# A change to a kernel

A Trainium2 kernel in raw Bass. Each change is traced through the code before it is run; then its result is given, and at the end why.

## The inputs

From the reference program:

~~~python
D_MODEL = 1024
BATCH = 1
SEQ = 256
DEPTH = 2
N_MIXERS = 2
N_META = 16
RMS_EPS = 1e-6
RET_HEADS = 4
RET_QK_DIM = D_MODEL // RET_HEADS
RET_V_DIM = 2 * D_MODEL // RET_HEADS
RET_CHUNK = 128
ROPE_BASE = 10000.0
LRU_WIDTH = D_MODEL
LRU_BLOCKS = 4
LRU_BLOCK_W = LRU_WIDTH // LRU_BLOCKS
LRU_C = 8.0
LRU_CONV_W = 4
LRU_CONV_LEFT = 2
FFN_HIDDEN = 3 * D_MODEL
FFN_CONV_W = 3
FFN_CONV_LEFT = 1
N_RET = (DEPTH + 1) // 2
N_LRU = DEPTH // 2
kernel_name = "hybrid_retention_rglru_convffn_encoder"
_drawn_inputs = setup_inputs
def setup_inputs(seed: int = 0) -> dict:
    key = jax.random.key(seed)
    ks = jax.random.split(key, 20)
    D, R, F, NB, bw = D_MODEL, LRU_WIDTH, FFN_HIDDEN, LRU_BLOCKS, LRU_BLOCK_W
    nrm = jax.random.normal
    a0 = jax.random.uniform(ks[12], (N_LRU, 2, R), jnp.float32, 0.9, 0.999)
    p = a0 ** (1.0 / LRU_C)
    lam = jnp.log(p) - jnp.log1p(-p)
    return {
        "x": nrm(ks[0], (BATCH, SEQ, D), jnp.float32),
        "meta_tokens": nrm(ks[1], (N_META, D), jnp.float32),
        "norm_gains": 1.0 + 0.05 * nrm(ks[2], (DEPTH, 4, D), jnp.float32),
        "ret_w_in": nrm(ks[3], (N_RET, D, 6 * D), jnp.float32) * D ** -0.5,
        "ret_w_out": nrm(ks[4], (N_RET, 2 * D, D), jnp.float32) * (2 * D) ** -0.5,
        "lru_w_in": nrm(ks[5], (N_LRU, D, 2 * R), jnp.float32) * D ** -0.5,
        "lru_conv_w": nrm(ks[6], (N_LRU, LRU_CONV_W, R), jnp.float32) * LRU_CONV_W ** -0.5,
        "lru_conv_b": 0.01 * nrm(ks[7], (N_LRU, R), jnp.float32),
        "lru_w_a": nrm(ks[8], (N_LRU, 2, NB, bw, bw), jnp.float32) * bw ** -0.5,
        "lru_b_a": 0.01 * nrm(ks[9], (N_LRU, 2, R), jnp.float32),
        "lru_w_i": nrm(ks[10], (N_LRU, 2, NB, bw, bw), jnp.float32) * bw ** -0.5,
        "lru_b_i": 0.01 * nrm(ks[11], (N_LRU, 2, R), jnp.float32),
        "lru_lambda": lam,
        "lru_w_out": nrm(ks[13], (N_LRU, R, D), jnp.float32) * R ** -0.5,
        "ffn_w_in": nrm(ks[14], (DEPTH, D, 2 * F), jnp.float32) * D ** -0.5,
        "ffn_conv_w": nrm(ks[15], (DEPTH, FFN_CONV_W, 2 * F), jnp.float32) * FFN_CONV_W ** -0.5,
        "ffn_conv_b": 0.01 * nrm(ks[16], (DEPTH, 2 * F), jnp.float32),
        "ffn_w_out": nrm(ks[17], (DEPTH, F, D), jnp.float32) * F ** -0.5,
    }
def setup_inputs(seed=0):
    import zlib
    import numpy as np
    out = dict(_drawn_inputs(seed))
    spreads = {}
    factors = {'lru_b_a': 45.412, 'lru_b_i': 27.139, 'ffn_conv_b': 3.056}
    for name, (base, spread) in spreads.items():
        noise = np.random.default_rng([zlib.crc32(name.encode()), seed]).standard_normal(out[name].shape)
        drawn = base * np.exp(spread * noise) if base else spread * noise
        out[name] = __import__('jax').numpy.asarray(drawn.astype(out[name].dtype))
    for name, factor in factors.items():
        out[name] = (out[name] * factor).astype(out[name].dtype)
    return out
~~~

## The kernel

This version passes the check below. Parts that the changes do not touch are left out, as marked.

~~~python
from contextlib import ExitStack
import concourse.bass as bass
from concourse import mybir
import numpy as np
F32 = mybir.dt.float32
F16 = mybir.dt.float16
ALU = mybir.AluOpType
ACTF = mybir.ActivationFunctionType
AX_X = mybir.AxisListType.X
P = 128
BANK = 512
EPS = 1e-6
W_SCALE = 2.0 ** 6
A_SCALE = 2.0 ** 4
UNSCALE = 1.0 / (W_SCALE * A_SCALE)
D = 1024
SEQ = 256
META = 16
T = SEQ + META
DT = D // P
HEADS = 4
FFN = 3 * D
FT = FFN // P
# ... lines 24 to 29 left out
KC = 8
CW = 512
SUB = 4
RET_IN = [3 * h for h in range(HEADS)]
RET_OUT = 3 * HEADS
FFN_CHUNKS = 2 * FFN // CW
FFN_OUT_K = FFN // (KC * P)
# ... lines 37 to 42 left out
FFN1_OUT = FFN1_IN + FFN_CHUNKS
CHUNKS = FFN1_OUT + 2 * FFN_OUT_K
# ... lines 45 to 51 left out
def used(c, q=SUB - 1):
    return SUB * RANK[c] + q + 1
# ... lines 54 to 73 left out
def build(nc, tokens, gain_cols, gains, lru_pars, ffn_pars, ret_w_in, ret_w_out, lru_w_in, lru_w_a, lru_w_i, lru_w_out,
          ffn_w_in, ffn_w_out, ident, rope, decay, out):
    ctx = ExitStack()
    with ctx:
        def sb(name, shape, dt=F32):
            return ctx.enter_context(nc.sbuf_tensor(name, shape, dt))
        def sem(name):
            return ctx.enter_context(nc.semaphore(name))
# ... lines 82 to 90 left out
        y_hi = sb("y_hi", [P, FT, T], F16)
        y_lo = sb("y_lo", [P, FT, T], F16)
# ... lines 93 to 99 left out
        eps_sb = sb("eps_sb", [P, 1])
# ... lines 101 to 107 left out
        fin_s = sb("fin_s", [P, 8, 2])
# ... lines 109 to 138 left out
        R_HI, R_LO = 32, 64
# ... lines 140 to 171 left out
        g_row = mT.rearrange("p a b -> p (a b)")[:, 0:D]
        fin = sq.rearrange("p a b -> p (a b)")[:, 0:2 * D].rearrange("p (a b) -> p a b", b=D)
        fin_sq = work[:, 0:BANK]
        ps = ctx.enter_context(nc.psum_tensor("ps", [P, 8, BANK], F32))
        X, Y = 0, 4
        GATE_SET = [X, Y, X, Y, Y, X, Y, X]
        STAT = X
        STAT_IN = Y + 3
        H_ROW = [X + 2, X + 3, Y + 2, Y + 3]
# ... lines 181 to 183 left out
        LC, LB, LBA, LBI, LL = 0, 32, 40, 56, 72
# ... lines 185 to 200 left out
        w_used = sem("w_used")
# ... lines 202 to 257 left out
        xlo_made = sem("xlo_made")
        gates_up = sem("gates_up")
        r_out = sem("r_out")
        exps = sem("exps")
        rates = sem("rates")
        q_made = sem("q_made")
        a_made = sem("a_made")
        root = sem("root")
        scanned = sem("scanned")
        gt_out = sem("gt_out")
        gt_gelu = sem("gt_gelu")
        ly_raw = sem("ly_raw")
        hrow_up = sem("hrow_up")
# ... lines 271 to 277 stand in the diff
        dve_step = sem("dve_step")
        pool_step = sem("pool_step")
        def landed(c):
            gates = sum(g <= c and g % 2 == c % 2 for g in (GW0, GW1))
            return 32 * (c // 2 + 1) + 32 * gates
        def flat(w, c, q):
            return w[c % 2][:, 2 * q:2 * q + 2, :].rearrange("p a b -> p (a b)")
        def part(low, c, q):
            if c in elsewhere:
                return elsewhere[c][low][:, 2 * CW * q:2 * CW * (q + 1)]
            return (w_hi, w_lo)[low][RING_RANK[c] % 2][:, 2 * q:2 * q + 2, :].rearrange("p a b -> p (a b)")
        def weights(c):
            if c in elsewhere:
                return [v.rearrange("p (k n) -> p k n", n=CW) for v in elsewhere[c]]
            return w_hi[RING_RANK[c] % 2], w_lo[RING_RANK[c] % 2]
        block = ctx.enter_context(nc.Block())
        @block.sync
        def _(sp):
            def load(c, pieces, i=0, halves=(0, 1)):
                s = c % 2
                for half in halves:
                    if c >= 2:
                        sp.wait_ge(wlo_made, SUB * (c - 2) + 2 * half + 2 + 2 * SUB * i)
# ... lines 301 to 303 left out
            def rows(w, k0, half):
                k = k0 + half * KC // 2
                return w.rearrange("(k p) n -> p k n", p=P)[:, k:k + KC // 2, :]
            def half_slot(c, half):
                return stage[c % 2][:, half * KC // 2:(half + 1) * KC // 2, :]
# ... lines 309 to 325 left out
            def first_rows(k0, n):
                return [(stage[0][:, k0:k0 + n, side * 2 * P:(side + 1) * 2 * P],
                         wi.rearrange("(k p) n -> p k n", p=P)[:, k0:k0 + n, side * D:side * D + 2 * P]) for side in range(2)]
            def load_tokens(n):
                dt, count = TOKEN_LOADS[n]
                sp.dma_start(hT[:, dt:dt + count, :], tokens[:, dt:dt + count, :]).then_inc(x_landed[n], 16)
# ... lines 332 to 337 left out
            for h in range(HEADS):
                if h:
                    load_pair(RET_IN[h], wi, h * 2 * P, D + h * 2 * P)
                load_plain(RET_IN[h] + 1, wi, 0, 2 * D + h * HEAD_V)
# ... lines 342 to 347 left out
                load_plain(RET_IN[h] + 2, wi, 0, 4 * D + h * HEAD_V)
            for n, (half, kg) in enumerate(RET_OUT_ORDER):
                load_plain(RET_OUT + n, wo, kg * KC, half * CW)
# ... lines 351 to 376 left out
            sp.dma_start(g_row, gains[1, 3, :].partition_broadcast(P)).then_inc(g_row_landed, 16)
            for b in range(4):
                sp.wait_ge(fin_out, b + 1)
                tt, half = b // 2, b % 2
                sp.dma_start(out[0, tt * P:(tt + 1) * P, half * BANK:(half + 1) * BANK],
                             fin[:, tt, half * BANK:(half + 1) * BANK]).then_inc(stored, 16)
            sp.wait_ge(stored, 64)
        @block.scalar
        def _(act):
            def prep(c, q, i=0):
# ... lines 387 to 392 left out
                elif c == GT0:
                    act.wait_ge(w_used, used(ffn_out(0, 2 * FFN_OUT_K - 2)))
                elif c == XR1:
                    act.wait_ge(w_used, used(FFN0_IN + 1))
                elif c == FFN1_IN + 1:
                    act.wait_ge(w_used, used(XR1))
                elif c == LRU_OUT + 1:
                    act.wait_ge(gates_up, 8)
                elif c >= 2 and c not in elsewhere:
                    act.wait_ge(w_used, freed(c, q) + 2 * SUB * i)
                act.activation(part(0, c, q), flat(stage, c, q), ACTF.Copy, scale=W_SCALE).then_inc(whi_made, 1)
            def estimate(bank, t0, up, n_up, n):
# ... lines 405 to 407 left out
                act.activation(rs0[:, t0:T], ps[:, bank, t0:T], ACTF.Abs_reciprocal_sqrt,
                               bias=eps_sb[:, 0:1]).then_inc(rs_est, 1)
            def load_estimate_table():
                act.activation(est_warm[:], eps_sb[:], ACTF.Abs_reciprocal_sqrt)
            def high(i, dt, t0):
                act.activation(a_hi[:, dt, t0:T], hT[:, dt, t0:T], ACTF.Copy,
                               scale=gain(2 * i, dt)).then_inc(ahi_made, 1)
            def norm_input(i, t0, weights_after=()):
                for n, dt in enumerate(JOIN_ORDER):
                    act.wait_ge(h_new, (i - 1) * DT + n + 1)
                    high(i, dt, t0)
                    act.activation(sq[:, dt, t0:T], hT[:, dt, t0:T], ACTF.Square).then_inc(h_sq, 1)
                    if n in weights_after:
                        prep(FFN1_IN + 1, weights_after.index(n))
            def norm_tokens():
                for dt in range(DT):
                    act.wait_ge(x_landed[TOKEN_LOAD_OF[dt]], 16)
                    high(0, dt, 0)
                    if dt < 2:
                        act.wait_ge(first_landed[dt], 32)
                        act.activation(w_hi[0][:, dt, :], stage[0][:, dt, :], ACTF.Copy,
                                       scale=W_SCALE).then_inc(whi_made if dt else first_high, 1)
                    elif dt % 2:
                        prep(0, dt // 2)
                    if dt % 2:
                        act.activation(sq[:, dt - 1:dt + 1, :], hT[:, dt - 1:dt + 1, :],
                                       ACTF.Square).then_inc(h_sq, 2)
            def estimate_input(i, t0):
                estimate(STAT_IN, t0, ms_up, MEAN[("pre", i)], ESTIMATE[("pre", i)])
            def out_square(c, i, half, n, t0, q=SUB - 1):
                if c == LRU_OUT + 1 and n < 3:
                    act.wait_ge(bank_up, 3 * half + n + 1)
                elif n == 0 or half == 1 or c == LRU_OUT + 1:
                    act.wait_ge(w_used, used(c, n if c in STAGGERED else q))
                act.activation(sq[:, half * 4 + n, t0:T], ps[:, (X, Y)[half] + n, t0:T], ACTF.Square,
                               scale=UNSCALE).then_inc(m_sq, 1)
# ... lines 444 to 446 left out
            for n in range(2):
                act.dma_start(hT[:, n, :], tokens[:, n, :]).then_inc(x_landed[n], 16)
# ... lines 449 to 458 left out
            def head_y(h):
                act.wait_ge(y_raw, h + 1)
                act.activation(y_hi[:, 4 * h:4 * h + 4, :], oT, ACTF.Copy).then_inc(yhi_made, 1)
            for h in range(HEADS):
                c = RET_IN[h]
                def qk_high(x):
                    act.wait_ge(rot_done, 2 * h + x + 1)
                    act.activation(halves(qk_hi, x), halves(rotq, x), ACTF.Copy).then_inc(qkhi_made, 1)
# ... lines 467 to 489 left out
                act.activation(s_hi[0:META, 2, :], sT[0:META, 2, :], ACTF.Copy).then_inc(shi_made, 1)
# ... lines 491 to 493 left out
                for n, (_, m) in enumerate(TOK_TILES):
                    act.activation(vs[0:m, n, :], ps[0:m, Y + n, :], ACTF.Copy, scale=-0.5 * UNSCALE * A_SCALE,
                                   accum_out=vsum[0:m, n, 0:1]).then_inc(vs_out, 1)
                for n, (_, m) in enumerate(TOK_TILES):
                    act.wait_ge(vmean, NTT * h + n + 1)
                    if n == 2:
                        act.activation(v_hi[R_HI:R_HI + m, n, :], vs[0:m, n, :], ACTF.Identity,
                                       bias=vsum[0:m, n, 1:2])
                    act.activation(v_hi[0:m, n, :], vs[0:m, n, :], ACTF.Identity,
                                   bias=vsum[0:m, n, 1:2]).then_inc(vhi_made, 1)
# ... lines 504 to 513 left out
                for n in range(4):
                    last = act.activation(osq[:, n, :], ps[:, Y + n, 0:T], ACTF.Square,
                                          scale=1.0 / A_SCALE ** 2)
                last.then_inc(o_sq, 1)
                act.wait_ge(g_out, h + 1)
                act.activation(gT, gT, ACTF.Silu, scale=-0.5 * UNSCALE).then_inc(g_silu, 1)
                for q in range(SUB):
                    prep(c + 4, q)
                if h == 0:
                    act.wait_ge(par_raw, 1)
                    act.activation(lam[:, 0, :], par[:, LL:LL + 16], ACTF.Abs).then_inc(lam_abs, 1)
                    act.wait_ge(lam_abs, 1)
                    act.activation(lam[:, 1, :], lam[:, 0, :], ACTF.Exp, scale=-1.0).then_inc(lam_exp, 1)
# ... lines 527 to 542 left out
            def ffn_chunk(layer, first_in, j):
# ... lines 544 to 549 left out
                for n in range(4):
                    last = act.activation(u_cv[b][:, n, t0:T], u_in[b][:, n, t0:T], ACTF.Identity,
                                          scale=tap_col(layer, j, 1, n), bias=tap_col(layer, j, 3, n))
                last.then_inc(mid_tap, 1)
                for n in range(4):
                    last = act.activation(u_left[:, n, t0:T - 1], u_in[b][:, n, t0:T - 1], ACTF.Copy,
                                          scale=tap_col(layer, j, 0, n))
# ... lines 557 to 562 left out
                act.activation(u_y[b][:, :, t0:T], u_cv[b][:, 2:4, t0:T],
                               ACTF.Gelu_apprx_tanh).then_inc(gelu_done, 1)
                prep(c + 3, 0)
                act.wait_ge(fy_raw, n0 + 1)
                act.activation(y_hi[:, 2 * j:2 * j + 2, t0:T], u_y[b][:, :, t0:T], ACTF.Copy).then_inc(yhi_made, 1)
# ... lines 568 to 591 left out
            def x_middle(k, tiles):
                act.wait_ge(x_out, k + 1)
                for n in tiles:
                    j = 4 * k + n
                    act.activation(xc[:, j, :], x_raw[k][:, n, :], ACTF.Identity, scale=lpar(LC, LRU_LEFT * DT + j),
                                   bias=lpar(LB, j)).then_inc(x_mid, 1)
            def x_high(k, pair):
                act.wait_ge(x_conv, 2 * k + pair + 1)
                act.activation(xc_hi[k][:, 2 * pair:2 * pair + 2, :], xc[:, 4 * k + 2 * pair:4 * k + 2 * pair + 2, :],
                               ACTF.Copy).then_inc(xhi_made, 1)
            def gates(n):
                blk, d, s = n // 2, n % 2, GATE_SET[n]
                act.wait_ge(gates_up, n + 1)
                for to, base, first in ((lr, LBA, s), (li, LBI, s + 2)):
                    for m in range(2):
                        last = act.activation(to[blk][:, d, m, :], ps[:, first + m, 0:T], ACTF.Tanh,
                                              scale=UNSCALE / 2, bias=lpar(base, d * DT + 2 * blk + m))
# ... lines 609 to 611 left out
            def block_exps(blk):
# ... lines 613 to 615 left out
                for d, m, j in pairs_of(blk):
                    last = act.activation(la[blk][:, d, m, :], lr[blk][:, d, m, :], ACTF.Exp,
                                          scale=spc[:, 1, j:j + 1], bias=spc[:, 1, j:j + 1])
                last.then_inc(exps, 1)
            def block_tanhs(blk):
                act.wait_ge(exps, blk + 1)
                for d, m, j in pairs_of(blk):
                    last = act.activation(lr[blk][:, d, m, :], lr[blk][:, d, m, :], ACTF.Tanh,
                                          scale=spc[:, 0, j:j + 1], bias=spc[:, 0, j:j + 1])
                last.then_inc(rates, 1)
            def block_root(blk):
                act.wait_ge(q_made, blk + 1)
                act.activation(lr[blk], lr[blk], ACTF.Sqrt).then_inc(root, 1)
            def block_decay(blk):
                act.wait_ge(q_made, blk + 1)
                act.wait_ge(scanned, 2)
                act.activation(a_late[blk], la[blk], ACTF.Copy, scale=-1.0, bias=1.0).then_inc(a_made, 1)
            def gate_gelu(k):
                act.wait_ge(gt_out, k + 1)
                act.activation(ggel[k][:, :, T0_LRU_OUT:T], ggel[k][:, :, T0_LRU_OUT:T], ACTF.Gelu_apprx_tanh,
                               scale=-0.5 * UNSCALE).then_inc(gt_gelu, 1)
            def lru_y(blk):
                act.wait_ge(ly_raw, blk + 1)
                act.activation(y_hi[:, 2 * blk:2 * blk + 2, T0_LRU_OUT:T],
                               xc[:, 2 * blk:2 * blk + 2, T0_LRU_OUT:T], ACTF.Copy).then_inc(yhi_made, 1)
            act.activation(est_warm[:], eps_sb[:], ACTF.Tanh)
# ... lines 642 to 680 left out
            prep(LRU_OUT + 1, 3)
            for q in range(SUB - 1):
                prep(LRU_OUT + 2, q)
            load_estimate_table()
            lru_y(3)
            prep(LRU_OUT + 2, 3)
            out_squares(LRU_OUT + 1, 2, 0, T0_LRU_OUT, 2)
            out_squares(LRU_OUT + 1, 2, 1, T0_LRU_OUT)
            estimate(STAT, T0_LRU_OUT, ms_up, MEAN[("post", 2)], ESTIMATE[("post", 2)])
            norm_input(3, T0_LRU_OUT, (4, 6))
            prep(FFN1_IN + 1, 2)
            prep(FFN1_IN + 1, 3)
# ... lines 693 to 698 stand in the diff
                if c + 2 < CHUNKS:
                    for q in range(SUB):
                        if (n, q) not in ((0, 0), (0, 1)):
# ... lines 702 to 722 stand in the diff
            def mark(ins):
                step[0] += 1
                ins.then_inc(dve_step, 1)
                return step[0]
            def after(n):
                dve.wait_ge(dve_step, n)
            def link(ins):
                after(mark(ins))
            def prep(c, q, i=0):
                dve.wait_ge(whi_made, SUB * c + q + 1 + 2 * SUB * i)
                if c in (GW0, GW1):
                    dve.wait_ge(fylo_made, FFN_CHUNKS)
                elif c >= 2 and c not in elsewhere:
                    dve.wait_ge(w_used, freed(c, q) + 2 * SUB * i)
                dve.scalar_tensor_tensor(out=part(1, c, q), in0=flat(stage, c, q), scalar=W_SCALE, in1=part(0, c, q),
                                         op0=ALU.mult, op1=ALU.subtract).then_inc(wlo_made, 1)
            def rsqrt(to, bank, t0, n):
                dve.wait_ge(rs_est, n)
                link(dve.tensor_tensor(rs1[:, t0:T], rs0[:, t0:T], rs0[:, t0:T], ALU.mult))
                link(dve.scalar_tensor_tensor(out=rs1[:, t0:T], in0=ps[:, bank, t0:T], scalar=EPS,
                                              in1=rs1[:, t0:T], op0=ALU.add, op1=ALU.mult))
                dve.scalar_tensor_tensor(out=to[:, t0:T], in0=rs1[:, t0:T], scalar=3.0, in1=rs0[:, t0:T],
                                         op0=ALU.subtract, op1=ALU.mult).then_inc(rs_made, 1)
# ... lines 746 to 748 left out
            def norm_low(i, n, dt, t0):
                dve.wait_ge(ahi_made, i * DT + n + 1)
                dve.scalar_tensor_tensor(out=a_lo[:, dt, t0:T], in0=hT[:, dt, t0:T], scalar=gain(2 * i, dt),
                                         in1=a_hi[:, dt, t0:T], op0=ALU.mult,
                                         op1=ALU.subtract).then_inc(alo_made, 1)
            def out_scale(i, t0):
                for dt in range(2):
                    dve.wait_ge(m_sq, i * DT + dt + 1)
                    last = dve.tensor_scalar(mT[:, dt, t0:T], ps[:, X + dt, t0:T], gain(2 * i + 1, dt), None,
                                             ALU.mult)
                last.then_inc(m_scaled, 1)
            def residual(i, t0):
                rsqrt(rs, STAT, t0, ESTIMATE[("post", i)])
                dve.wait_ge(m_scaled, i + 1)
                for n in range(DT + 1):
                    if n < DT:
                        dt = JOIN_ORDER[n]
                        to = mT[:, dt, t0:T]
                        if dt < 2:
                            link(dve.tensor_tensor(to, to, rs[:, t0:T], ALU.mult))
                        else:
                            link(dve.scalar_tensor_tensor(out=to, in0=ps[:, (X, Y)[dt // 4] + dt % 4, t0:T],
                                                          scalar=gain(2 * i + 1, dt), in1=rs[:, t0:T],
                                                          op0=ALU.mult, op1=ALU.mult))
                        dve.tensor_tensor(hT[:, dt, t0:T], hT[:, dt, t0:T], to, ALU.add).then_inc(h_new, 1)
# ... lines 774 to 777 left out
                mark(dve.tensor_tensor(two, two, four, ALU.add))
# ... lines 779 to 782 left out
                link(dve.tensor_tensor(six, six, sq[:, 6:8, t0:T], ALU.add))
                link(dve.tensor_tensor(two, two, six, ALU.add))
                dve.tensor_tensor(sq_sum[:, t0:T], sq[:, 0, t0:T], sq[:, 1, t0:T], ALU.add).then_inc(sum_h, 1)
            dve.memset(y_lo[:, 0, :], 0.0).then_inc(warm_set, 1)
            dve.memset(eps_sb[:], EPS).then_inc(eps_set, 1)
# ... lines 788 to 790 left out
            dve.tensor_scalar(norms[:, :, 1, :], norms[:, :, 1, :], -UNSCALE / 2, None,
                              ALU.mult).then_inc(gain_ready, 1)
            for dt in range(DT):
                norm_low(0, dt, dt, 0)
                if dt < 2:
                    dve.wait_ge(whi_made if dt else first_high, 1)
                    dve.scalar_tensor_tensor(out=w_lo[0][:, dt, :], in0=stage[0][:, dt, :], scalar=W_SCALE,
                                             in1=w_hi[0][:, dt, :], op0=ALU.mult,
                                             op1=ALU.subtract).then_inc(wlo_made if dt else first_low, 1)
                elif dt % 2:
                    prep(0, dt // 2)
            for n in range(2):
                dve.wait_ge(h_sq, 4 * n + 4)
                dve.tensor_tensor(sq[:, 4 * n:4 * n + 2, :], sq[:, 4 * n:4 * n + 2, :], sq[:, 4 * n + 2:4 * n + 4, :],
                                  ALU.add).then_inc(sq_pair, 1)
            dve.wait_ge(sq_pair, 2)
            dve.tensor_tensor(sq[:, 0:2, :], sq[:, 0:2, :], sq[:, 4:6, :], ALU.add).then_inc(sum_h, 1)
# ... lines 808 to 824 left out
            def head_low(h):
                dve.wait_ge(yhi_made, h + 1)
                dve.tensor_tensor(y_lo[:, 4 * h:4 * h + 4, :], oT, y_hi[:, 4 * h:4 * h + 4, :],
                                  ALU.subtract).then_inc(ylo_made, 1)
            def parameters():
                dve.wait_ge(par_landed, 32)
                taps = cpar.rearrange("p l c (t g n) -> p (l c) t g n", t=4, g=2)
                for g in range(2):
                    scale = A_SCALE if g == 0 else 1.0
# ... lines 834 to 842 left out
            def lru_rates():
                dve.wait_ge(lam_exp, 1)
                t_, z, z2, p_ = lam[:, 1, :], lam[:, 2, :], lam[:, 3, :], lam[:, 4, :]
# ... lines 846 to 860 left out
            for h in range(HEADS):
# ... lines 862 to 864 left out
                dve.wait_ge(w_used, used(c))
# ... lines 866 to 869 left out
                def qk_low(x):
                    dve.wait_ge(qkhi_made, 2 * h + x + 1)
                    dve.tensor_tensor(halves(qk_lo, x), halves(rotq, x), halves(qk_hi, x),
                                      ALU.subtract).then_inc(qklo_made, 1)
                def v_evict():
                    dve.wait_ge(w_used, used(c + 1))
                    times_rs(vT, Y).then_inc(v_out, 1)
# ... lines 877 to 903 left out
                dve.tensor_tensor(s_hi[R_HI:R_HI + META, 2, :], sT[0:META, 2, :], s_hi[0:META, 2, :],
                                  ALU.subtract).then_inc(slo_made, 1)
# ... lines 906 to 922 left out
                dve.wait_ge(w_used, used(c + 2))
                times_rs(gT, X).then_inc(g_out, 1)
# ... lines 925 to 947 left out
            def ffn_chunk(layer, first_in, j):
# ... lines 949 to 952 left out
                dve.wait_ge(w_used, used(c))
# ... lines 954 to 965 left out
                dve.tensor_tensor(u_cv[b][:, :, t0 + 1:T], u_cv[b][:, :, t0 + 1:T], u_left[:, :, t0:T - 1],
                                  ALU.add).then_inc(conv_done, 1)
# ... lines 968 to 973 left out
                dve.tensor_tensor(y_lo[:, 2 * j:2 * j + 2, t0:T], u_y[b][:, :, t0:T], y_hi[:, 2 * j:2 * j + 2, t0:T],
                                  ALU.subtract).then_inc(fylo_made, 1)
# ... lines 976 to 988 left out
            def x_evict(k):
                dve.wait_ge(w_used, used((XR0, XR1)[k]))
                times_rs(x_raw[k], (X, Y)[k]).then_inc(x_out, 1)
# ... lines 992 to 1008 left out
            def x_low(k, pair):
                dve.wait_ge(xhi_made, 2 * k + pair + 1)
                dve.tensor_tensor(xc_lo[k][:, 2 * pair:2 * pair + 2, :], xc[:, 4 * k + 2 * pair:4 * k + 2 * pair + 2, :],
                                  xc_hi[k][:, 2 * pair:2 * pair + 2, :], ALU.subtract).then_inc(xlo_made, 1)
# ... lines 1013 to 1028 left out
            def lru_scan(blk, v, a=None):
# ... lines 1030 to 1037 left out
                for d, h, t0 in ((0, hf, 0), (1, hb, T0_LRU_OUT)):
                    for m in range(2):
                        way = slice(None, None, 1 - 2 * d)
                        last = dve.tensor_tensor_scan(h[:, 2 * blk + m, t0:T][:, way], decay_of[:, d, m, t0:T][:, way],
                                                      li[blk][:, d, m, t0:T][:, way], 0.0, ALU.mult, ALU.add)
                last.then_inc(scanned, 1)
                two = slice(2 * blk, 2 * blk + 2)
                dve.wait_ge(scanned, blk + 1)
                return mark(dve.tensor_tensor(hf[:, two, T0_LRU_OUT:T], hf[:, two, T0_LRU_OUT:T],
                                              hb[:, two, T0_LRU_OUT:T], ALU.add))
            def gate_evict(k):
                dve.wait_ge(w_used, used((GT0, GT1)[k]))
                times_rs(ggel[k], (X, Y)[k], T0_LRU_OUT).then_inc(gt_out, 1)
            def lru_y(blk, both):
                two = slice(2 * blk, 2 * blk + 2)
# ... lines 1053 to 1057 left out
            def lru_y_low(blk):
                two = slice(2 * blk, 2 * blk + 2)
                dve.wait_ge(yhi_made, Y_LRU + blk + 1)
                dve.tensor_tensor(y_lo[:, two, T0_LRU_OUT:T], xc[:, two, T0_LRU_OUT:T],
                                  y_hi[:, two, T0_LRU_OUT:T], ALU.subtract).then_inc(ylo_made, 1)
# ... lines 1063 to 1102 left out
            prep(LRU_OUT + 1, 1)
            lru_y_low(2)
            both[3] = lru_scan(3, v[3])
            lru_y(3, both[3])
            prep(LRU_OUT + 1, 2)
            lru_y_low(3)
            prep(LRU_OUT + 1, 3)
            prep(LRU_OUT + 2, 0)
            out_scale(2, T0_LRU_OUT)
            for q in range(1, SUB):
                prep(LRU_OUT + 2, q)
            residual(2, T0_LRU_OUT)
            prep(FFN1_IN + 1, 2)
# ... lines 1116 to 1130 stand in the diff
                    dve.scalar_tensor_tensor(out=fin[:, tt, cols], in0=fin[:, tt, cols], scalar=r,
                                             in1=ps[:, H_ROW[2 * tt + half], :], op0=ALU.mult,
                                             op1=ALU.add).then_inc(fin_out, 1)
            for n in range(2 * FFN_OUT_K):
                c = FFN1_OUT + n
# ... lines 1136 to 1157 stand in the diff
            def link(ins):
                step[0] += 1
                ins.then_inc(pool_step, 1)
                pool.wait_ge(pool_step, step[0])
            def sum_tiles(signal, n_tiles, t0, ready, n_ready):
                pool.wait_ge(ready, n_ready + 2)
                ins = pool.tensor_tensor(sq_sum[:, t0:T], sq[:, 0, t0:T], sq[:, 1, t0:T], ALU.add)
                for dt in range(2, n_tiles):
                    link(ins)
                    pool.wait_ge(ready, n_ready + dt + 1)
                    ins = pool.tensor_tensor(sq_sum[:, t0:T], sq_sum[:, t0:T], sq[:, dt, t0:T], ALU.add)
                ins.then_inc(signal, 1)
            def sum_output(i, n_tiles, t0):
                sum_tiles(sum_m, n_tiles, t0, m_sq, i * DT)
            for n, size in enumerate((D, HEAD_V)):
# ... lines 1173 to 1175 left out
            for h in range(HEADS):
                pool.wait_ge(o_sq, h + 1)
                link(pool.tensor_tensor(osq[:, 0:2, :], osq[:, 0:2, :], osq[:, 2:4, :], ALU.add))
                pool.tensor_tensor(osq[:, 0, :], osq[:, 0, :], osq[:, 1, :], ALU.add).then_inc(sum_o, 1)
# ... lines 1180 to 1184 left out
        def _(pe):
# ... lines 1186 to 1189 left out
            def chunk(c, banks, xh, xl, k0, t0, first=True, last=True, need=None, i=0, stat=None, stat_k=KC - 1,
                      bank3=None):
                wh, wl = weights(c)
                for k in range(KC):
                    if k % 2 == 0:
                        pe.wait_ge(wlo_made, SUB * c + k // 2 + 1 + 2 * SUB * i)
# ... lines 1196 to 1199 left out
                    for n in range(4):
                        if bank3 and k == 0 and n == 3:
                            bank3()
                        col = slice(n * P, (n + 1) * P)
                        mm = three(ps[:, banks + n, t0:T], wh[:, k, col], wl[:, k, col],
                                   xh[:, k0 + k, t0:T], xl[:, k0 + k, t0:T],
                                   first and k == 0, last and k == KC - 1)
                    if k % 2 == 1:
                        mm.then_inc(w_used, 1)
            def chunk_bank3_last(c, banks, xh, xl, t0, stat, stat_k, bank3):
                wh, wl = weights(c)
                def tile(n, k):
                    col = slice(n * P, (n + 1) * P)
                    return three(ps[:, banks + n, t0:T], wh[:, k, col], wl[:, k, col], xh[:, k, t0:T],
                                 xl[:, k, t0:T], k == 0, k == KC - 1)
                for q in range(SUB):
                    pe.wait_ge(whi_made, SUB * c + q + 1)
                    if 2 * q == stat_k:
                        stat()
                    for k in (2 * q, 2 * q + 1):
                        for n in range(3):
                            col = slice(n * P, (n + 1) * P)
                            pe.matmul(ps[:, banks + n, t0:T], wh[:, k, col], xh[:, k, t0:T], start=k == 0, stop=False)
                            pe.matmul(ps[:, banks + n, t0:T], wh[:, k, col], xl[:, k, t0:T], start=False, stop=False)
                    pe.wait_ge(wlo_made, SUB * c + q + 1)
                    for k in (2 * q, 2 * q + 1):
                        for n in range(3):
                            pe.matmul(ps[:, banks + n, t0:T], wl[:, k, n * P:(n + 1) * P], xh[:, k, t0:T],
                                      start=False, stop=k == KC - 1)
                bank3()
                for k in range(KC):
                    mm = tile(3, k)
                    if k % 2 == 1:
                        mm.then_inc(w_used, 1)
            def chunk_first():
                wh, wl = weights(0)
                for ks in ((0,), (1,), (2, 3), (4, 5), (6, 7)):
# ... lines 1237 to 1249 left out
                    for k in ks:
                        for n in range(4):
                            mm = pe.matmul(ps[:, X + n, 0:T], wl[:, k, n * P:(n + 1) * P], a_hi[:, k, :], start=False,
                                           stop=k == KC - 1)
                        if k % 2 == 1:
                            mm.then_inc(w_used, 1)
            def normed(i):
                return lambda k: pe.wait_ge(alo_made, i * DT + k + 1)
            def chunk_normed(c, i, t0):
                wh, wl = weights(c)
                for at, k in enumerate(JOIN_ORDER):
                    if at % 2 == 0:
                        pe.wait_ge(wlo_made, SUB * c + max(k // 2, 1) + 1)
                    pe.wait_ge(ahi_made, i * DT + at + 1)
# ... lines 1264 to 1269 left out
                    pe.wait_ge(alo_made, i * DT + at + 1)
                    for n in range(4):
                        mm = pe.matmul(ps[:, X + n, t0:T], wh[:, k, n * P:(n + 1) * P], a_lo[:, k, t0:T],
                                       start=False, stop=at == KC - 1)
                    if at == 3:
                        mm.then_inc(w_used, 2)
                    elif at > 3 and at % 2:
                        mm.then_inc(w_used, 1)
# ... lines 1278 to 1291 left out
            def mean_part(i, t0, dt, start=False):
# ... lines 1293 to 1298 left out
                mm = pe.matmul(ps[:, STAT, t0:T], ones_sb[:, 0, :],
                               sq_sum[:, t0:T] if dt is None else sq[:, dt, t0:T], start=start, stop=dt == DT - 1)
                if dt == DT - 1:
                    mm.then_inc(ms_up, 1)
# ... lines 1303 to 1305 left out
            def staggered(c, i, k0):
                pe.wait_ge(wlo_made, SUB * (c + 1))
                wh, wl = weights(c)
                for n in range(4):
                    col = slice(n * P, (n + 1) * P)
                    for k in range(KC):
                        mm = three(ps[:, Y + n, 0:T], wh[:, k, col], wl[:, k, col],
                                   y_hi[:, k0 + k, 0:T], y_lo[:, k0 + k, 0:T], False, k == KC - 1)
                    mm.then_inc(w_used, 1)
# ... lines 1315 to 1326 left out
            for h in range(HEADS):
# ... lines 1328 to 1339 left out
                for k in range(2):
                    pe.wait_ge(qklo_made, 2 * h + k + 1)
                    for n, (m0, m) in enumerate(TOK_TILES):
                        key = slice(m0, m0 + m)
                        mm = three(ps[0:m, X + n, 0:T], qk_hi[:, 2 + k, key], qk_lo[:, 2 + k, key],
                                   qk_hi[:, k, :], qk_lo[:, k, :], k == 0, k == 1)
                mm.then_inc(s_up, 1)
# ... lines 1347 to 1349 left out
                for n, (m0, m) in enumerate(TOK_TILES):
                    for e in range(4):
                        mm = pe.transpose(ps[0:m, Y + n, e * P:(e + 1) * P], vT[:, e, m0:m0 + m], ident_sb[:])
                mm.then_inc(vt_up, 1)
# ... lines 1354 to 1358 left out
                for e in range(4):
# ... lines 1360 to 1363 left out
                    mm = pe.matmul(ps[:, Y + e, 0:T], v_hi[0:R_LO + META, 2, col], s_hi[0:R_LO + META, 2, :],
                                   start=False, stop=True)
                mm.then_inc(o_up, 1)
# ... lines 1367 to 1387 left out
            for n in range(2 * FFN_OUT_K - 1):
                half, kg = divmod(n, FFN_OUT_K)
                if kg == 0:
                    pe.wait_ge(u_out, FFN_CHUNKS - 1 + half)
                chunk(ffn_out(0, n), (X, Y)[half], y_hi, y_lo, kg * KC, 0, kg == 0, kg == FFN_OUT_K - 1,
                      need=gated(0) if half == 0 else None)
            staggered(ffn_out(0, 2 * FFN_OUT_K - 1), 1, (FFN_OUT_K - 1) * KC)
            def lru_gates(k, free):
                wh, wl = [v[k].rearrange("p (q g k e) -> p q g k e", q=4, g=2, k=2) for v in (gw_hi, gw_lo)]
                for q in range(4):
# ... lines 1398 to 1403 left out
                    for g in range(2):
                        for m in range(2):
                            for kk in range(2):
                                col = slice(m * P, (m + 1) * P)
                                mm = three(ps[:, s + 2 * g + m, 0:T], wh[:, q, g, kk, col],
                                           wl[:, q, g, kk, col], xc_hi[k][:, b2 + kk, :],
                                           xc_lo[k][:, b2 + kk, :], kk == 0, kk == 1)
                    mm.then_inc(gates_up, 1)
            chunk_normed(XR0, 2, 0)
            chunk_bank3_last(XR1, Y, a_hi, a_lo, 0, mean_input(2, 0), 2, stat_in_read(2))
            lru_gates(0, [(x_out, 1), (x_out, 2), (r_out, 1), (r_out, 2)])
            pe.wait_ge(r_out, 3)
            chunk(GT0, X, a_hi, a_lo, 0, T0_LRU_OUT)
            lru_gates(1, [(r_out, 4), (gt_out, 1), (r_out, 5), (r_out, 6)])
            pe.wait_ge(r_out, 7)
            chunk(GT1, Y, a_hi, a_lo, 0, T0_LRU_OUT)
            pe.wait_ge(r_out, 8)
            for blk in range(LRU_BLOCKS):
                c = LRU_OUT + blk // 2
                wh, wl = weights(c)
                pe.wait_ge(yhi_made, Y_LRU + blk + 1)
                for half in range(2):
# ... lines 1426 to 1428 left out
                    pe.wait_ge(wlo_made, SUB * c + q + 1)
                    if half == 0:
                        for m in range(4):
                            for kk in range(2):
                                k, o = 2 * blk + kk, ps[:, X + m, T0_LRU_OUT:T]
                                for w in (wh, wl):
                                    pe.matmul(o, w[:, 2 * q + kk, m * P:(m + 1) * P], y_hi[:, k, T0_LRU_OUT:T],
                                              start=k == 0 and w is wh, stop=False)
                        pe.wait_ge(ylo_made, HEADS + blk + 1)
                    for m in range(4):
                        col = slice(m * P, (m + 1) * P)
                        for kk in range(2):
                            k, o = 2 * blk + kk, ps[:, (X, Y)[half] + m, T0_LRU_OUT:T]
                            if half == 0:
                                mm = pe.matmul(o, wh[:, 2 * q + kk, col], y_lo[:, k, T0_LRU_OUT:T], start=False,
                                               stop=k == DT - 1)
                            else:
                                mm = three(o, wh[:, 2 * q + kk, col], wl[:, 2 * q + kk, col],
                                           y_hi[:, k, T0_LRU_OUT:T], y_lo[:, k, T0_LRU_OUT:T], k == 0, k == DT - 1)
                        if blk == LRU_BLOCKS - 1 and m < 3:
                            mm.then_inc(bank_up, 1)
                    mm.then_inc(w_used, 1)
            for dt in range(DT):
                mean_part(2, T0_LRU_OUT, dt, start=dt == 0)
            keep_clock(0)
            ffn_in(1, FFN1_IN, 3)
            def residual_rows(half_set):
                for b in (2 * half_set, 2 * half_set + 1):
                    tt, half = b // 2, b % 2
                    for n in range(4):
                        t0 = META + tt * P
                        mm = pe.transpose(ps[:, H_ROW[b], n * P:(n + 1) * P], hT[:, half * 4 + n, t0:t0 + P],
                                          ident_sb[:])
# ... lines 1462 to 1473 stand in the diff
                    if k % 2 == 0:
                        pe.wait_ge(wlo_made, SUB * c + k // 2 + 1)
                    if half == 0:
                        gated(1)(kg * KC + k)
                    wh, wl = [v[:, k, :] for v in weights(c)]
                    for tt in range(2):
                        mm = tokens(tt, half, kg * KC + k, wh, wl)
                    if k % 2 == 1:
                        mm.then_inc(w_used, 1)
                if n == 0:
                    pe.wait_ge(u_out, 2 * FFN_CHUNKS)
# ... lines 1485 to 1495 stand in the diff
def laid_out(inputs):
    tokens = np.concatenate([inputs["meta_tokens"], inputs["x"][0]]).reshape(T, DT, P).transpose(2, 1, 0)
    lru_pars = np.concatenate([columns(inputs[name]) for name in
                               ("lru_conv_w", "lru_conv_b", "lru_b_a", "lru_b_i", "lru_lambda")], 1)
    taps = np.concatenate([inputs["ffn_conv_w"], inputs["ffn_conv_b"][:, None]], 1)
    ffn_pars = taps.reshape(2, 4, 2, FFN_CHUNKS, 2, P).transpose(5, 0, 3, 1, 2, 4).reshape(P, 2, FFN_CHUNKS, 16)
    return {"tokens": tokens, "gain_cols": columns(inputs["norm_gains"]), "gains": inputs["norm_gains"],
            "lru_pars": lru_pars, "ffn_pars": ffn_pars}
def constants():
    ident = np.eye(P, dtype=np.float32)
    d = D // HEADS
    inv = np.float32(10000.0) ** (-np.arange(0, d, 2, dtype=np.float32) / np.float32(d))
    ang = np.arange(T, dtype=np.float32)[None, :] * inv[:, None]
    rope = np.stack([np.cos(ang), np.sin(ang)], 1).astype(np.float32) * np.float32(-0.5 * UNSCALE * A_SCALE)
# ... lines 1510 to 1513 left out
def kernel(**inputs):
# ... lines 1515 to 1524 left out
    args.append(nc.dram_tensor("out", (1, SEQ, D), F32, kind="ExternalOutput").ap())
# ... lines 1526 to 1528 left out
~~~

## The check

Each version is built for the chip and then run in the instruction-level simulator with its race detector on. The run must end, and the outputs must be finite and agree with the reference within bounds. A version can fail by a data race, a semaphore race, a deadlock, NaN or inf, wrong values, a read of memory that it has not written, or a refusal by the build. The simulator fills memory that was never written with NaN and refuses most reads of bytes that still belong to an earlier tile.

## Change 1, to the kernel above

~~~diff
--- before.py
+++ after.py
@@ -271,7 +271,7 @@
         g_row_landed = sem("g_row_landed")
         fin_sum = sem("fin_sum")
         fin_m = sem("fin_m")
-        fin_ms = sem("fin_ms")
+        fin_base = sem("fin_base")
         fin_est = sem("fin_est")
         fin_out = sem("fin_out")
         stored = sem("stored")
@@ -693,6 +693,16 @@
             estimate_input(3, T0_LRU_OUT)
             prep(FFN1_IN + 2, 0)
             prep(FFN1_IN + 2, 1)
+            def fin_square(bank, cols, total, n_before):
+                if n_before:
+                    act.wait_ge(fin_sum, n_before)
+                act.activation(fin_sq[:, cols], ps[:, bank, cols], ACTF.Square, scale=UNSCALE,
+                               accum_out=total).then_inc(fin_sum, 1)
+            def fin_estimate(tt, total, base, n_sum, n_base):
+                act.wait_ge(fin_sum, n_sum)
+                act.wait_ge(fin_base, n_base)
+                act.activation(fin_s[:, 3, tt:tt + 1], total, ACTF.Abs_reciprocal_sqrt, scale=1.0 / D,
+                               bias=base).then_inc(fin_est, 1)
             ffn_in(1, FFN1_IN)
             for n in range(2 * FFN_OUT_K):
                 c = FFN1_OUT + n
@@ -702,21 +712,18 @@
                             prep(c + 2, q)
                 if n == 2 * FFN_OUT_K - 2:
                     load_estimate_table()
-                if n in (FFN_OUT_K, 2 * FFN_OUT_K - 1):
-                    half = n // FFN_OUT_K - (n == FFN_OUT_K)
+                if n == FFN_OUT_K:
                     for tt in range(2):
-                        last_c = FFN1_OUT + (half + 1) * FFN_OUT_K - 1
-                        act.wait_ge(w_used, used(last_c, 0 if (half, tt) == (1, 0) else SUB - 1))
-                        b = 2 * half + tt
-                        if b:
-                            act.wait_ge(fin_sum, b)
-                        act.activation(fin_sq, ps[:, (X, Y)[half] + tt, :], ACTF.Square, scale=UNSCALE,
-                                       accum_out=fin_s[:, half, tt:tt + 1]).then_inc(fin_sum, 1)
-                        if half:
-                            act.wait_ge(fin_ms, tt + 1)
-                            act.activation(fin_s[:, 3, tt:tt + 1], fin_s[:, 2, tt:tt + 1],
-                                           ACTF.Abs_reciprocal_sqrt, scale=1.0 / D,
-                                           bias=eps_sb[:, 0:1]).then_inc(fin_est, 1)
+                        act.wait_ge(w_used, used(FFN1_OUT + FFN_OUT_K - 1))
+                        fin_square(X + tt, slice(0, BANK), fin_s[:, 0, tt:tt + 1], tt)
+            act.wait_ge(w_used, used(CHUNKS - 1, 0))
+            fin_square(Y, slice(0, BANK), fin_s[:, 1, 0:1], 2)
+            fin_estimate(0, fin_s[:, 1, 0:1], fin_s[:, 6, 0:1], 3, 1)
+            act.wait_ge(w_used, used(CHUNKS - 1, 1))
+            fin_square(Y + 1, slice(0, BANK // 2), fin_s[:, 1, 1:2], 3)
+            act.wait_ge(w_used, used(CHUNKS - 1))
+            fin_square(Y + 1, slice(BANK // 2, BANK), fin_s[:, 2, 1:2], 4)
+            fin_estimate(1, fin_s[:, 2, 1:2], fin_s[:, 7, 1:2], 5, 2)
         @block.vector
         def _(dve):
             step = [0]
@@ -1116,15 +1123,18 @@
             prep(FFN1_IN + 1, 3)
             rsqrt_input(3, T0_LRU_OUT)
             ffn_in(1, FFN1_IN)
-            def final(tt):
-                ms, r0, t_, r = [fin_s[:, n, tt:tt + 1] for n in (2, 3, 4, 5)]
+            def fin_scale(bank, at, cols):
+                dve.scalar_tensor_tensor(out=fin[:, at, cols], in0=ps[:, bank, cols.start % BANK:(cols.stop - 1) % BANK + 1],
+                                         scalar=-UNSCALE / 2, in1=g_row[:, cols], op0=ALU.mult,
+                                         op1=ALU.mult).then_inc(fin_m, 1)
+            def final(tt, total, base, n_sum, n_scaled):
+                ms, r0, t_, r = [fin_s[:, n, tt:tt + 1] for n in (4, 3, 5, 4)]
+                dve.wait_ge(fin_sum, n_sum)
+                link(dve.tensor_scalar(ms, total, 1.0 / D, base, ALU.mult, ALU.add))
                 dve.wait_ge(fin_est, tt + 1)
-                link(dve.tensor_scalar(ms, ms, 1.0 / D, EPS, ALU.mult, ALU.add))
-                link(dve.tensor_tensor(t_, r0, r0, ALU.mult))
-                link(dve.tensor_tensor(t_, t_, ms, ALU.mult))
-                link(dve.scalar_tensor_tensor(out=r, in0=t_, scalar=3.0, in1=r0, op0=ALU.subtract,
-                                              op1=ALU.mult))
-                dve.wait_ge(fin_m, 3 + tt)
+                link(dve.tensor_scalar(t_, ms, r0, r0, ALU.mult, ALU.mult))
+                link(dve.scalar_tensor_tensor(out=r, in0=t_, scalar=3.0, in1=r0, op0=ALU.subtract, op1=ALU.mult))
+                dve.wait_ge(fin_m, n_scaled)
                 dve.wait_ge(hrow_up, 2)
                 for half in range(2):
                     cols = slice(half * BANK, (half + 1) * BANK)
@@ -1136,22 +1146,27 @@
                 if c + 2 < CHUNKS:
                     for q in range(SUB):
                         prep(c + 2, q)
-                if n in (FFN_OUT_K, 2 * FFN_OUT_K - 1):
-                    half = n // FFN_OUT_K - (n == FFN_OUT_K)
-                    if half == 0:
-                        dve.wait_ge(g_row_landed, 16)
+                if n == FFN_OUT_K:
+                    dve.wait_ge(g_row_landed, 16)
+                    dve.wait_ge(w_used, used(FFN1_OUT + FFN_OUT_K - 1))
                     for tt in range(2):
-                        b = 2 * half + tt
-                        dve.wait_ge(fin_sum, b + 1)
-                        if half:
-                            dve.tensor_tensor(fin_s[:, 2, tt:tt + 1], fin_s[:, 0, tt:tt + 1],
-                                              fin_s[:, 1, tt:tt + 1], ALU.add).then_inc(fin_ms, 1)
-                        dve.scalar_tensor_tensor(out=fin[:, tt, half * BANK:(half + 1) * BANK],
-                                                 in0=ps[:, (X, Y)[half] + tt, :], scalar=-UNSCALE / 2,
-                                                 in1=g_row[:, half * BANK:(half + 1) * BANK],
-                                                 op0=ALU.mult, op1=ALU.mult).then_inc(fin_m, 1)
-                        if half:
-                            final(tt)
+                        fin_scale(X + tt, tt, slice(0, BANK))
+                    dve.wait_ge(fin_sum, 2)
+                    dve.tensor_scalar(fin_s[:, 6, :], fin_s[:, 0, :], 1.0 / D, EPS, ALU.mult,
+                                      ALU.add).then_inc(fin_base, 1)
+            dve.wait_ge(fin_base, 1)
+            dve.wait_ge(w_used, used(CHUNKS - 1, 0))
+            fin_scale(Y, 0, slice(BANK, 2 * BANK))
+            final(0, fin_s[:, 1, 0:1], fin_s[:, 6, 0:1], 3, 3)
+            dve.wait_ge(w_used, used(CHUNKS - 1, 1))
+            fin_scale(Y + 1, 1, slice(BANK, BANK + BANK // 2))
+            dve.wait_ge(fin_sum, 4)
+            dve.tensor_scalar(fin_s[:, 7, 1:2], fin_s[:, 1, 1:2], 1.0 / D, fin_s[:, 6, 1:2], ALU.mult,
+                              ALU.add).then_inc(fin_base, 1)
+            dve.wait_ge(w_used, used(CHUNKS - 1))
+            fin_scale(Y + 1, 1, slice(BANK + BANK // 2, 2 * BANK))
+            dve.wait_ge(fin_base, 2)
+            final(1, fin_s[:, 2, 1:2], fin_s[:, 7, 1:2], 5, 5)
         @block.gpsimd
         def _(pool):
             step = [0]
@@ -1462,12 +1477,12 @@
                 mm.then_inc(hrow_up, 1)
             pe.wait_ge(u_out, 2 * FFN_CHUNKS - 1)
             residual_rows(0)
-            def tokens(tt, half, k, wh, wl):
+            def tokens(tt, half, k, wh, wl, cols=slice(0, BANK)):
                 tok = slice(META + tt * P, META + (tt + 1) * P)
-                yh, yl, o = y_hi[:, k, tok], y_lo[:, k, tok], ps[:, (X, Y)[half] + tt, :]
-                pe.matmul(o, yh, wh, start=k == 0, stop=False)
-                pe.matmul(o, yh, wl, start=False, stop=False)
-                return pe.matmul(o, yl, wh, start=False, stop=k == FT - 1)
+                yh, yl, o = y_hi[:, k, tok], y_lo[:, k, tok], ps[:, (X, Y)[half] + tt, cols]
+                pe.matmul(o, yh, wh[:, cols], start=k == 0, stop=False)
+                pe.matmul(o, yh, wl[:, cols], start=False, stop=False)
+                return pe.matmul(o, yl, wh[:, cols], start=False, stop=k == FT - 1)
             for n in range(2 * FFN_OUT_K - 1):
                 c, (half, kg) = FFN1_OUT + n, divmod(n, FFN_OUT_K)
                 for k in range(KC):
@@ -1485,11 +1500,10 @@
                     residual_rows(1)
             c = CHUNKS - 1
             pe.wait_ge(wlo_made, SUB * CHUNKS)
-            for tt in range(2):
+            for tt, cols in ((0, slice(0, BANK)), (1, slice(0, BANK // 2)), (1, slice(BANK // 2, BANK))):
                 for k in range(KC):
-                    mm = tokens(tt, 1, (FFN_OUT_K - 1) * KC + k, *[v[:, k, :] for v in weights(c)])
-                    if (tt, k) in ((0, 7), (1, 3), (1, 5), (1, 7)):
-                        mm.then_inc(w_used, 1)
+                    mm = tokens(tt, 1, (FFN_OUT_K - 1) * KC + k, *[v[:, k, :] for v in weights(c)], cols)
+                mm.then_inc(w_used, 2 if cols.start else 1)
 _PLAIN = ["ret_w_in", "ret_w_out", "lru_w_in", "lru_w_a", "lru_w_i", "lru_w_out", "ffn_w_in", "ffn_w_out"]
 def columns(v):
     return v.reshape(-1, P).T
~~~

### Trace

1. Hunks in order.
 - Semaphore `fin_ms` is replaced by `fin_base`.
 - ACT gains `fin_square` (PSUM bank into `fin_sq`, sum into a `fin_s` column) and `fin_estimate`.
 - The ACT tail now squares X, X+1, Y, then Y+1 in two column halves.
 - DVE gains `fin_scale`; `final` takes total, base and counts, with `fin_s` slots 3, 4, 5.
 - The DVE tail takes its PSUM waits from `w_used`, where it had waited on `fin_sum`; `fin_s` slots 6 and 7 hold bases.
 - PE `tokens` gains `cols`; the last chunk runs three groups: bank Y whole, bank Y+1 columns 0:256, bank Y+1 columns 256:512.

2. Do the `w_used` counts still fit? `used(c, q)` is `SUB * RANK[c] + q + 1`. Before the last chunk the count is 4·RANK. The groups add 1, 1 and `2 if cols.start else 1`, which is 1, 1, 2. So q=0 is met after bank Y, q=1 after Y+1 left, q=3 after Y+1 right. All increments come from PE, whose matmuls complete in program order. The counts close.

3. Accumulation of the split bank. In the last chunk k runs from 16 to 23, so `start=k == 0` is false everywhere. The one start in bank Y+1 belongs to chunk n=3, with full columns by default. No zero region is cleared between the halves, and each half adds to its own set bits. By the set bits, values in Y+1 are right.

4. Slices in `fin_scale`, with BANK 512. `slice(0,512)` gives 0 to 511%512+1=512. `slice(512,1024)` gives 0:512. `slice(512,768)` gives 0:256. `slice(768,1024)` gives 256:512. Output columns of `fin` and columns of `g_row` use the unreduced slice, so the shapes agree.

5. `fin_sum` and `fin_sq`. ACT increments: X→1, X+1→2, Y→3, Y+1 left→4, Y+1 right→5. Each square waits for `n_before` = 0, 1, 2, 3, 4, so the scratch rewrites are ordered. The sums go to slots [0,0], [0,1], [1,0], [1,1] and [2,1]. All lie within `[P, 8, 2]`.

6. Bases. DVE waits `fin_sum` 2, then writes slot 6 as sum/D + EPS for both columns (`fin_base` 1). It waits `fin_base` 1 and `fin_sum` 4, then writes [7,1] = [1,1]/D + [6,1] (`fin_base` 2). `fin_estimate(0)` uses [1,0] with bias [6,0] after 3 and 1; `fin_estimate(1)` uses [2,1] with bias [7,1] after 5 and 2. Each adds every partial sum once. Every operand is written and waited for before its read.

7. `final`. `ms` and `r` share slot 4. `ms` is made under `link`, `t_` = ms·r0·r0 is linked, and then `r` overwrites slot 4 from `t_` and `r0`; `ms` is no longer needed. Both pointer scalars are fp32 `[P,1]` SBUF columns, which is legal. The sign of (t−3)·r0 with `-UNSCALE / 2` is as before. `n_scaled` is 3 for tt=0 (X, X+1, Y) and 5 for tt=1 (both halves as well). `fin_out` still reaches 4 in the order the stores expect.

8. Can the tail wait in a circle? ACT's second estimate needs `fin_base` 2, which DVE makes after `final(0)`; that needs `fin_est` 1, which ACT issues before waiting for q=1. DVE's `fin_sum` 4 comes from ACT's left square, which needs only PE and `fin_sum` 3. PE does not wait on either in its last chunk once `wlo_made` is full. No cycle.

9. Does something still separate ACT from DVE on bank Y? ACT: `act.wait_ge(w_used, used(CHUNKS - 1, 0))` and then `fin_square(Y, ...)`. DVE: `dve.wait_ge(w_used, used(CHUNKS - 1, 0))` and then `fin_scale(Y, ...)`. Both become ready on the same increment. The removed text had `dve.wait_ge(fin_sum, b + 1)` before the DVE read, even for half 0, where DVE used no sum; the same ordering stands in `out_scale`, with `dve.wait_ge(m_sq, i * DT + dt + 1)`. Nothing replaces it here. The Trainium skill, on its PSUM page, says that two different engines on one bank and quadrant at once collide, ScalarE read against VectorE read included, with wrong data for the readers. So this pair is unordered on one bank.

10. Bank X at n=3 has the same shape: ACT and DVE each wait only for `used(FFN1_OUT + FFN_OUT_K - 1)`. The preceding `prep` calls may shift the two in time, DVE's last one following ACT's, but no wait orders the bank reads.

11. Bank Y+1 is the sharper case. After the left group raises `w_used` to q=1, PE goes straight on: `(1, slice(BANK // 2, BANK))`, 8 k-steps of three matmuls with 256 columns each, all writing `ps[:, Y+1, 256:512]`. No wait stands between the groups. Meanwhile ACT passes `used(CHUNKS - 1, 1)` and reads `ps[:, Y+1, 0:256]`, and DVE passes the same value and reads the same columns. Are the columns disjoint? Yes, so no byte is shared. Does that close the question? The PSUM page answers that a collision is by bank and quadrant, disjoint columns included, and its rule is to guard by bank rather than by address. All 128 partitions are used on both sides, so every quadrant coincides.

12. Is an overlap likely in time? The right group takes 24 matmuls of 256 columns, at the tensor page's warm isolated gap about 109 ns each, some 2.6 µs. ACT's left square may start as soon as q=1 is seen, if its estimate for tt=0 is done, and that had the whole left group's similar time to finish. So reads of Y+1 fall inside PE's writes to Y+1. Old code gave each engine a whole finished bank: tt=0 used Y and tt=1 used Y+1.

13. Remaining places. `fin` lies on `sq` and `fin_sq` on `work`; the last printed uses of `sq` belong to the third norm, far earlier on the PE chain that `w_used` closes. The carving of `work` into its other views is in left-out lines. ACT's table: `load_estimate_table` runs at n=4, and Square and Copy follow in the tail as before.

14. Weighing. Semaphore counts, slots, arithmetic and operands all close. Open are the same-bank accesses: ACT against DVE on X, X+1, Y and Y+1, and PE writes against ACT and DVE reads on Y+1, with no wait between them. A detector that judges PSUM by bank should meet the conflict on Y (or X, earlier in the run) and certainly on Y+1. A detector that compares only bytes would see disjoint columns and shared reads. The forecast is a data race in the form of a PSUM bank conflict.

Verdict before the run: it fails with a data race (chance of passing: 27 in 100).

### Result

The version failed with a data race.

~~~text
PsumBankConflict: PSUM bank conflict (core 0): DVE READ(ps) and the earlier Activation READ(ps) both use PSUM bank 0, partitions 0-31, and nothing orders them: the earlier instruction is Activation instruction #763 and engine DVE is only synchronized with Activation instructions through #762.
Prior Instruction I-1881 : ACT Activation wait:S[w_used]>=220 out=[dt.float32@work_set:[[10880, 128], [1, 512]], dt.float32@fin_s_set:[[16, 128], [1, 1]]] in=[dt.float32@ps_set:[[4096, 128], [1, 512]], 0, 0.0009765625, 0] func=ActivationFunctionType.Square  update:S[fin_sum]++1
Current Instruction I-3576 : DVE TensorScalarPtr wait:S[w_used]>=220 out=[dt.float32@sq_set:[[2176, 128], [1, 512]]] in=[dt.float32@ps_set:[[4096, 128], [1, 512]], -0.00048828125, dt.float32@mT_set:[[2176, 128], [1, 512]]] op0=AluOpType.mult reverse0=False op1=AluOpType.mult reverse1=False apply_transpose=False is_tensor_scalar_addr=False is_scalar_tensor_tensor=True is_tensor_tensor_scan=False negate_second_output=False  update:S[fin_m]++1
~~~

## Trying a fix

Steps 9 to 11 found this fault; step 10's pair stopped the run. The message's bank 0 is X: DVE's instruction I-3576 scales it while ACT's #763 squares it, both on `w_used` 220. DVE is synchronized only through #762. Y and Y+1 repeat the slip.

~~~diff
--- before.py
+++ after.py
@@ -178,5 +178,6 @@
         STAT = X
         STAT_IN = Y + 3
-        H_ROW = [X + 2, X + 3, Y + 2, Y + 3]
+        H_ROW = [X + 2, X + 3, Y + 2, X + 1]
+        RIGHT = Y + 3
         GN = X + 3
         def gain(norm, dt):
@@ -723,5 +724,5 @@
             fin_square(Y + 1, slice(0, BANK // 2), fin_s[:, 1, 1:2], 3)
             act.wait_ge(w_used, used(CHUNKS - 1))
-            fin_square(Y + 1, slice(BANK // 2, BANK), fin_s[:, 2, 1:2], 4)
+            fin_square(RIGHT, slice(BANK // 2, BANK), fin_s[:, 2, 1:2], 4)
             fin_estimate(1, fin_s[:, 2, 1:2], fin_s[:, 7, 1:2], 5, 2)
         @block.vector
@@ -1149,21 +1150,19 @@
                 if n == FFN_OUT_K:
                     dve.wait_ge(g_row_landed, 16)
-                    dve.wait_ge(w_used, used(FFN1_OUT + FFN_OUT_K - 1))
                     for tt in range(2):
+                        dve.wait_ge(fin_sum, tt + 1)
                         fin_scale(X + tt, tt, slice(0, BANK))
-                    dve.wait_ge(fin_sum, 2)
                     dve.tensor_scalar(fin_s[:, 6, :], fin_s[:, 0, :], 1.0 / D, EPS, ALU.mult,
                                       ALU.add).then_inc(fin_base, 1)
             dve.wait_ge(fin_base, 1)
-            dve.wait_ge(w_used, used(CHUNKS - 1, 0))
+            dve.wait_ge(fin_sum, 3)
             fin_scale(Y, 0, slice(BANK, 2 * BANK))
             final(0, fin_s[:, 1, 0:1], fin_s[:, 6, 0:1], 3, 3)
-            dve.wait_ge(w_used, used(CHUNKS - 1, 1))
+            dve.wait_ge(fin_sum, 4)
             fin_scale(Y + 1, 1, slice(BANK, BANK + BANK // 2))
-            dve.wait_ge(fin_sum, 4)
             dve.tensor_scalar(fin_s[:, 7, 1:2], fin_s[:, 1, 1:2], 1.0 / D, fin_s[:, 6, 1:2], ALU.mult,
                               ALU.add).then_inc(fin_base, 1)
-            dve.wait_ge(w_used, used(CHUNKS - 1))
-            fin_scale(Y + 1, 1, slice(BANK + BANK // 2, 2 * BANK))
+            dve.wait_ge(fin_sum, 5)
+            fin_scale(RIGHT, 1, slice(BANK + BANK // 2, 2 * BANK))
             dve.wait_ge(fin_base, 2)
             final(1, fin_s[:, 2, 1:2], fin_s[:, 7, 1:2], 5, 5)
@@ -1480,8 +1479,12 @@
             def tokens(tt, half, k, wh, wl, cols=slice(0, BANK)):
                 tok = slice(META + tt * P, META + (tt + 1) * P)
-                yh, yl, o = y_hi[:, k, tok], y_lo[:, k, tok], ps[:, (X, Y)[half] + tt, cols]
+                bank = RIGHT if cols.start else (X, Y)[half] + tt
+                yh, yl, o = y_hi[:, k, tok], y_lo[:, k, tok], ps[:, bank, cols]
                 pe.matmul(o, yh, wh[:, cols], start=k == 0, stop=False)
                 pe.matmul(o, yh, wl[:, cols], start=False, stop=False)
                 return pe.matmul(o, yl, wh[:, cols], start=False, stop=k == FT - 1)
+            whole = slice(0, BANK)
+            groups = (((0, whole), (1, whole)),
+                      ((0, whole), (1, slice(0, BANK // 2)), (1, slice(BANK // 2, BANK))))
             for n in range(2 * FFN_OUT_K - 1):
                 c, (half, kg) = FFN1_OUT + n, divmod(n, FFN_OUT_K)
@@ -1492,14 +1495,17 @@
                         gated(1)(kg * KC + k)
                     wh, wl = [v[:, k, :] for v in weights(c)]
-                    for tt in range(2):
-                        mm = tokens(tt, half, kg * KC + k, wh, wl)
+                    for tt, cols in groups[half]:
+                        mm = tokens(tt, half, kg * KC + k, wh, wl, cols)
                     if k % 2 == 1:
                         mm.then_inc(w_used, 1)
                 if n == 0:
                     pe.wait_ge(u_out, 2 * FFN_CHUNKS)
+                if n == 2 * FFN_OUT_K - 2:
+                    pe.wait_ge(fin_sum, 2)
+                    pe.wait_ge(fin_m, 2)
                     residual_rows(1)
             c = CHUNKS - 1
             pe.wait_ge(wlo_made, SUB * CHUNKS)
-            for tt, cols in ((0, slice(0, BANK)), (1, slice(0, BANK // 2)), (1, slice(BANK // 2, BANK))):
+            for tt, cols in groups[1]:
                 for k in range(KC):
                     mm = tokens(tt, 1, (FFN_OUT_K - 1) * KC + k, *[v[:, k, :] for v in weights(c)], cols)
~~~

Each DVE scale now follows ACT's square of its bank through `fin_sum`. The right half accumulates from k=0 in Y+3, so PE's last group shares no bank with the left readers. Its residual rows move to X+1 after `fin_sum` 2 and `fin_m` 2, reached once chunk n=3 frees its weights. The risks are left-out uses of `H_ROW`, left-out waits before the `g_row` load, and the longer chain through PE; none looks likely. Chance of passing: 86 in 100.

The patched version passed the check.

The run confirms that the patched lines pass, though not on a chip. The patch cures the fault: DVE scales each bank after ACT's square, and PE's right group leaves Y+1 for Y+3. The split stays. Given up are DVE's scaling beside ACT's square and the early residual rows of `residual_rows(1)`, for which PE now waits. The move to Y+3 was not tested alone. The run met no deadlock; the printed lines alone could not show that, since some waits and any other uses of `H_ROW` are left out, as the forecast granted.

## Why change 1 failed

The rule is exclusion by bank and quadrant, for two reads as well; it comes from the message, and the Trainium skill's PSUM page agrees. No value passes between the reads. Before the change, DVE's `dve.wait_ge(fin_sum, b + 1)` kept them apart.

A run on the chip can be harmed: when the two reads overlap, that page gives error 1004 and mostly wrong data for the readers. Whether these two would overlap was not run.

The trace in hindsight. Steps 9 and 10 decided it: step 9 found the lost `fin_sum` wait, and step 10 placed the same pair on bank X.

Step 10, "each wait only for": DVE also waits for `g_row_landed`, which does not order it after ACT's Square. Step 8, "needs only PE and `fin_sum` 3": ACT's left square also queues behind `fin_estimate(0)`, which waits for `fin_base` 1; still no circle. Step 13, "Square and Copy follow in the tail": FFN_OUT_K is 3, so ACT's last Copy `prep` is at n=3, and after n=4 only Square and Abs_reciprocal_sqrt follow.

The result settles that the detector flags two reads of one bank; these two cover the same columns, so disjoint columns were not put to it. The first run stopped before the Y+1 fault of step 11. The patched version lacks that fault, as its right half accumulates in Y+3, so its pass does not show how the detector would judge it. Step 13 left `work` to left-out lines.

To carry over. When a change replaces a wait on another engine's semaphore with a wait on the common producer, check whether the old wait was also keeping two engines' reads of one PSUM bank apart, even where no value passes between them.
